# A change to a kernel

A Trainium2 kernel in Tile. Each change is traced through the code before it is run; then its result is given, and at the end why.

## The inputs

From the reference program:

~~~python
D_MODEL = 1024
BATCH = 1
SEQ = 128
DEPTH = 2
DEC_BATCH = 1
DEC_SEQ = 512
PAST_LEN = 256
GRID_W = 64
EPS = 1e-6
N_EVEN = (DEPTH + 1) // 2
N_ODD = DEPTH // 2
SSD_HEADS = 16
SSD_HEAD_DIM = 64
D_SSD = SSD_HEADS * SSD_HEAD_DIM
SSD_GROUPS = 2
SSD_STATE = 64
SSD_CONV_W = 4
SSD_CHUNK = 128
SSD_CONV_CH = D_SSD + 2 * SSD_GROUPS * SSD_STATE
ATT_HEADS = 8
ATT_HALF_DIM = 64
ATT_V_DIM = 2 * ATT_HALF_DIM
D_ATT = ATT_HEADS * ATT_V_DIM
Q_BLOCK = 128
ROPE_THETA = 10000.0
AXIS_ROT_DIM = ATT_HALF_DIM // 2
D_RNN = 1024
RNN_BLOCKS = 16
RNN_BLOCK_W = D_RNN // RNN_BLOCKS
RNN_CONV_W = 4
RG_C = 8.0
D_FF = 2816
FFN_CONV_W = 3
D_IN_EVEN = D_SSD + SSD_CONV_CH + 2 * SSD_HEADS + 3 * D_ATT
D_IN_ODD = 2 * D_RNN
kernel_name = 'hybrid_ssd_diffattn_rglru_dit_step'
~~~

The reference program's inputs, by name, type and shape:

~~~text
x_prompt: float32 [1, 128, 1024]
x_sample: float32 [1, 512, 1024]
c: float32 [1, 1024]
cache_attn_k: float32 [1, 1, 256, 8, 2, 64]
cache_attn_v: float32 [1, 1, 256, 8, 128]
state_ssd_fwd: float32 [1, 1, 16, 64, 64]
state_ssd_bwd: float32 [1, 1, 16, 64, 64]
state_lru_fwd: float32 [1, 1, 1024]
state_lru_bwd: float32 [1, 1, 1024]
c_ctx: float32 [1024]
w_mod: float32 [2, 1024, 6144]
b_mod: float32 [2, 6144]
norm_mix_g: float32 [2, 1024]
norm_ffn_g: float32 [2, 1024]
ssd_attn_w_in: float32 [1, 1024, 5408]
ssd_conv_w: float32 [1, 4, 1280]
ssd_conv_b: float32 [1, 1280]
ssd_a_log: float32 [1, 2, 16]
ssd_dt_bias: float32 [1, 2, 16]
ssd_d: float32 [1, 16]
ssd_norm_g: float32 [1, 1024]
diff_lambda: float32 [1, 4, 64]
diff_norm_g: float32 [1, 128]
ssd_attn_w_out: float32 [1, 2048, 1024]
lru_w_in: float32 [1, 1024, 2048]
lru_conv_w: float32 [1, 4, 1024]
lru_conv_b: float32 [1, 1024]
lru_wa: float32 [1, 2, 16, 64, 64]
lru_ba: float32 [1, 2, 1024]
lru_wx: float32 [1, 2, 16, 64, 64]
lru_bx: float32 [1, 2, 1024]
lru_lambda: float32 [1, 2, 1024]
lru_w_out: float32 [1, 1024, 1024]
ffn_w_up: float32 [2, 1024, 5632]
ffn_conv_w: float32 [2, 3, 5632]
ffn_conv_b: float32 [2, 5632]
ffn_w_down: float32 [2, 2816, 1024]
final_norm_g: float32 [1024]
~~~

## The kernel

This version passes the check below. Parts that the changes do not touch are left out, as marked.

~~~python
import heapq
import math
from contextlib import ExitStack
import concourse.bass as bass
import concourse.tile as tile
from concourse import mybir
from concourse._compat import with_exitstack
F32 = mybir.dt.float32
F32R = mybir.dt.float32r
AF = mybir.ActivationFunctionType
OP = mybir.AluOpType
AX = mybir.AxisListType.X
D = 1024
KD = D // 128
NP = 128
NS = 512
GAP = 2
S0 = NP + GAP
NT = S0 + NS
HALF = 322
OFF = 512 - HALF
EPS = 1e-6
D_FF = 2816
NF = D_FF // 128
HEADS = 8
PAST = 256
SWAP16 = list(range(16, 32)) + list(range(16))
CHUNKS = [(0, NP)] + [(S0 + 128 * i, S0 + 128 * (i + 1)) for i in range(NS // 128)]
STREAMS = ((0, slice(0, NP)), (1, slice(S0, NT)))
HALVES = ((0, HALF), (HALF, NT))
# ... lines 31 to 37 stand in the diff
    def __init__(self, nc, pool, items):
        self.nc, self.pool, self.items = nc, pool, items
        self.loaded = self.parted = self.next = 0
        self.raw, self.parts = {}, {}
        self.n_raw, self.n_part = 3, 3
        self.limit = len(items)
    def pump(self):
        while self.loaded < min(len(self.items), self.parted + self.n_raw, self.limit):
            ap, kt, w = self.items[self.loaded]
            t = self.pool.tile([128, 8, 128], F32, name="wraw", tag="wraw", bufs=self.n_raw)[:, :kt, :w]
            self.nc.sync.dma_start(t, ap.rearrange("(k p) c -> p k c", p=128))
            self.raw[self.loaded] = t
            self.loaded += 1
    def ahead(self):
        self.pump()
        while self.parted < len(self.items) and self.parted < self.next + self.n_part:
            ap, kt, w = self.items[self.parted]
            raw = self.raw.pop(self.parted)
            hi = self.pool.tile([128, 8, 128], F32R, name="whi", tag="whi", bufs=self.n_part)[:, :kt, :w]
            lo = self.pool.tile([128, 8, 128], F32R, name="wlo", tag="wlo", bufs=self.n_part)[:, :kt, :w]
            self.nc.scalar.copy(hi, raw)
            self.nc.gpsimd.tensor_sub(lo, raw, hi.bitcast(F32))
            self.parts[self.parted] = (hi, lo)
            self.parted += 1
            self.pump()
    def get(self):
        if self.next >= self.parted:
            self.ahead()
        p = self.parts.pop(self.next)
        self.next += 1
        return p
class Mods:
    def __init__(self, nc, pool, todo):
        self.nc, self.pool, self.todo = nc, pool, todo
        self.loaded = self.next = 0
        self.raw = {}
        self.n_first, self.first = 0, None
        self.late = None
        self.limit = len(todo)
    def pump(self):
        while self.loaded < self.limit:
            first = self.loaded < self.n_first
            if self.loaded >= (self.next + 16 if first else max(self.next, self.n_first) + 2):
                break
            ap = self.todo[self.loaded][0]
            w = ap.shape[-1]
            pool, n = (self.first, 16) if first else (self.pool, 2)
            t = pool.tile([128, w], F32, name="mraw", tag="mraw", bufs=n)
# ... lines 86 to 99 left out
def tile_hybrid_step(ctx: ExitStack, tc: tile.TileContext, a, o):
# ... lines 101 to 104 left out
    PSUM = bass.MemoryType.PSUM
    const = ctx.enter_context(tc.tile_pool(name="const", bufs=1))
    keep = ctx.enter_context(tc.tile_pool(name="keep", bufs=1))
    wpool = ctx.enter_context(tc.tile_pool(name="weights", bufs=1))
    dpool = ctx.enter_context(tc.tile_pool(name="scratch", bufs=1, space=bass.MemoryType.DRAM))
    ident = const.tile([128, 128], F32, name="ident")
    tri = const.tile([128, 2, 128], F32, name="tri")
    ones = const.tile([128, 128], F32, name="ones")
    zeros = const.tile([128, 32], F32, name="zeros")
    expo = const.tile([128, 8], F32, name="expo")
    X = keep.tile([128, KD, NT], F32, name="X")
# ... lines 116 to 129 left out
    rows("diff_g", vec(a["diff_norm_g"][0]), 1)
# ... lines 131 to 147 left out
    PC = const.tile([128, nblk * 128], F32, name="PC")
    pcol = {}
    def par(name, i=0, n=1):
        return PC[:, pcol[name] + i:pcol[name] + i + n]
# ... lines 152 to 154 left out
    nc.vector.memset(X[:, :, NP:S0], 0.0)
    for t in hhi + hlo:
        nc.scalar.copy(t[:, NP:S0], zeros[:, :GAP])
    modc = [const.tile([128, 2, 48], F32, name=f"modc{l}") for l in range(2)]
    acol = [[const.tile([128, 2, KD], F32, name=f"acol{l}{w}") for w in range(2)] for l in range(2)]
    scp = const.tile([128, KD, 32], F32, name="scp")
    acc_pool = ctx.enter_context(tc.tile_pool(name="acc", bufs=1))
    def fma(out, in0, scalar, in1, op0=OP.mult, op1=OP.add, **kw):
        nc.vector.scalar_tensor_tensor(out, in0, scalar, in1, op0=op0, op1=op1, **kw)
    def make_mod(l, part, kt, half=None):
# ... lines 165 to 185 left out
        def finish(acc):
# ... lines 187 to 191 left out
            bv = par(f"b_mod{l}", i0, n).rearrange("p (j t) -> p j t", t=2)
# ... lines 193 to 195 left out
            if part in (1, 4):
                g = par(("g_mix" if part == 1 else "g_ffn") + str(l), 2 * j0, n)
                for s in range(2):
                    fma(acol[l][part // 4][:, s, 2 * j0:2 * j0 + n], modc[l][:, s, i0:i0 + n], 1.0, g,
                        op0=OP.add, op1=OP.mult)
# ... lines 201 to 262 left out
    def after(n, f):
        heapq.heappush(k.events, (k.clock + n, k.count, f))
        k.count += 1
# ... lines 266 to 285 left out
    def drain(*es):
        until(lambda: not any(e in k.bg for e in es))
# ... lines 288 to 321 left out
    def conv_into(out, ps, cw, cb, ntaps, t, nt):
        left = ntaps // 2
        nc.scalar.activation(out, ps, AF.Identity, scale=par(cw, left * nt + t), bias=par(cb, t))
        for j in range(ntaps):
            s = j - left
            if s < 0:
                fma(out[:, -s:], ps[:, :NT + s], par(cw, j * nt + t), out[:, -s:])
            elif s > 0:
                fma(out[:, :NT - s], ps[:, s:], par(cw, j * nt + t), out[:, :NT - s])
    def square_acc(src, first):
        if first:
            nc.scalar.activation(k.sq, src, AF.Square)
        else:
            t = k.tmp.tile([128, NT], F32, name="sqt", tag=k.sq_tag, bufs=k.n_sqt)
            nc.scalar.activation(t, src, AF.Square)
            nc.vector.tensor_add(k.sq, k.sq, t)
# ... lines 338 to 344 left out
    def rstd_cols():
# ... lines 346 to 349 left out
        nc.vector.tensor_scalar(v, m[:, 0:80:16], 1.0 / D, EPS, op0=OP.mult, op1=OP.add)
# ... lines 351 to 364 left out
    def normed(src, A, B):
        rr = rstd_rows()
        ts = {}
        def low(kt):
            t = ts.pop(kt)
            if kt % 2 or not B:
                (nc.gpsimd if kt % 2 else nc.vector).tensor_sub(hlo[kt], t, hhi[kt].bitcast(F32))
                return
            for s, cols in STREAMS:
                fma(hlo[kt][:, cols], t[:, cols], B(s, kt), hhi[kt][:, cols].bitcast(F32), op0=OP.add, op1=OP.subtract)
        for kt in range(KD):
            t = ts[kt] = k.tmp.tile([128, NT], F32, name="sqt", tag=k.sq_tag, bufs=k.n_sqt)
            if kt % 2 or not B:
                nc.gpsimd.memset(t[:, NP:S0], 0.0)
            for s, cols in STREAMS:
                fma(t[:, cols], rr[s], A(s, kt), src[:, kt, cols], op0=OP.mult, op1=OP.mult)
                if B and kt % 2:
                    nc.scalar.activation(t[:, cols], t[:, cols], AF.Identity, bias=B(s, kt))
                elif B:
                    nc.scalar.activation(hhi[kt][:, cols], t[:, cols], AF.Identity, bias=B(s, kt))
            if kt % 2 or not B:
                nc.scalar.copy(hhi[kt], t)
            if kt:
                low(kt - 1)
        low(KD - 1)
    def modulated(l, which):
        normed(X, lambda s, kt: acol[l][which][:, s, kt:kt + 1],
               lambda s, kt: modc[l][:, s, 24 * which + kt:24 * which + kt + 1])
    def add_gated(ps, n, l, part):
        for s, cols in STREAMS:
            fma(X[:, n, cols], ps[:, cols], modc[l][:, s, 8 * part + n:8 * part + n + 1], X[:, n, cols])
    k.n_sqt, k.sq_tag = 3, "sqt"
    def psum_plan(pool, narrow):
        k.psum = pool
        k.m_tags = ["m", "o"]
        k.narrow = narrow
        k.wide_tag, k.wide_bufs = ("s", 2) if narrow else ("g", 3)
    sctx = ExitStack()
    def small_loads():
        pool = sctx.enter_context(tc.tile_pool(name="state", bufs=1, side="right"))
        dtb = pool.tile([128, 32], F32, name="dtb")
        nega = pool.tile([128, 32], F32, name="nega")
        dcol = pool.tile([128, 8], F32, name="dcol")
        def bcast(ap, n):
            return bass.AP(tensor=ap.tensor, offset=ap.offset, ap=[[0, 128], [1, n]])
        nc.gpsimd.dma_start(dtb, bcast(a["ssd_dt_bias"], 32))
        nc.gpsimd.dma_start(nega, bcast(a["ssd_a_log"], 32))
        for s in range(2):
            d = a["ssd_d"]
            nc.gpsimd.dma_start(dcol[64 * s:64 * s + 64],
                                bass.AP(tensor=d.tensor, offset=d.offset + s, ap=[[0, 64], [2, 8]]))
        ends = []
        for d, nm in enumerate(("state_ssd_fwd", "state_ssd_bwd")):
            t = pool.tile([128, 4, 2, 64], F32, name=f"ends{d}")
# ... lines 419 to 425 stand in the diff
            pool = st.enter_context(tc.tile_pool(name="p0", bufs=1))
            M.first = pool
            crow = pool.tile([16, 128], F32, name="crow")
            nc.sync.dma_start(ident, a["k_const"][:, 0:128])
            nc.sync.dma_start(crow[0:8], vec(a["c"][0]))
            nc.sync.dma_start(crow[8:16], vec(a["c_ctx"]))
            xt = pool.tile([128, 5, D], F32, name="xt")
            for c in range(5):
                nc.sync.dma_start(xt[:, c], a["x_sample"][0, 128 * c - 128:128 * c] if c else a["x_prompt"][0])
            prow = [pool.tile([128, 128], F32, name=f"prow{i}") for i in range(nblk)]
            if total % 128:
                nc.gpsimd.memset(prow[-1], 0.0)
            at = 0
            loads = []
            for name, ap, n in PAR:
                pcol[name] = at
                i = 0
                while i < n:
                    b, r = divmod(at + i, 128)
                    m = min(n - i, 128 - r)
                    loads.append((b, prow[b][r:r + m], ap[i:i + m]))
                    i += m
                at += n
            def param_loads(eng, blocks):
                for b, dst, ap in loads:
                    if b in blocks:
                        eng.dma_start(dst, ap)
            def params(b):
                m = k.psum.tile([128, 512], F32, name="pp", tag="g", bufs=2)
                nc.tensor.transpose(m[:, :128], prow[b], ident)
                nc.vector.tensor_copy(PC[:, 128 * b:128 * b + 128], m[:, :128])
            early_rows = [x for x in loads if x[0] == 0]
            for M.limit in range(4, 16):
                M.pump()
                if early_rows:
                    nc.sync.dma_start(*early_rows.pop(0)[1:])
            M.limit = len(todo)
            M.pump()
            W.limit = 4
            W.pump()
            m = mtile("m")
            nc.tensor.transpose(m[:, :16], crow, ident[:16, :16])
            th = pool.tile([128, 16], F32, name="th")
            nc.scalar.activation(th, m[:, :16], AF.Tanh, scale=0.5)
            s2 = pool.tile([128, 16], F32, name="s2")
            fma(s2, th, 1.0, m[:, :16], op0=OP.add, op1=OP.mult)
            nc.vector.memset(scp, 0.0)
            nc.vector.tensor_scalar(scp[:, :, 0:2], s2.rearrange("p (s k) -> p k s", s=2), 0.5, None, op0=OP.mult)
# ... lines 474 to 476 left out
            def unit_rows(c):
# ... lines 478 to 480 left out
                nc.vector.tensor_mul(xn[:, :, c0:c1], X[:, :, c0:c1], m[:, None, :128].to_broadcast([128, KD, 128]))
            for c, (c0, c1) in enumerate(CHUNKS):
                junk = pool.tile([128, D], F32, name="junk", tag="junk", bufs=1)
                if c % 2:
                    fma(junk, xt[:, c], 1.0, xt[:, c], op0=OP.mult, op1=OP.mult, accum_out=sums[:, c:c + 1])
                else:
                    nc.scalar.activation(junk, xt[:, c], AF.Square, accum_out=sums[:, c:c + 1])
                nc.vector.tensor_scalar(rs[:, c:c + 1], sums[:, c:c + 1], 1.0 / D, EPS, op0=OP.mult, op1=OP.add)
# ... lines 489 to 492 left out
                nc.scalar.copy(X[:, :, c0:c1], g.rearrange("p (k t) -> p k t", k=KD))
# ... lines 494 to 499 left out
            def scaled(kt):
                t = pool.tile([128, NT], F32, name="xs", tag="xs", bufs=2)
                nc.vector.memset(t[:, NP:S0], 0.0)
                for s, cols in STREAMS:
                    A, B = acol[0][0][:, s, kt:kt + 1], modc[0][:, s, kt:kt + 1]
                    nc.scalar.activation(hhi[kt][:, cols], xn[:, kt, cols], AF.Identity, scale=A, bias=B)
                    nc.vector.tensor_scalar(t[:, cols], xn[:, kt, cols], A, B, op0=OP.mult, op1=OP.add)
                (nc.gpsimd if kt in (5, 7) else nc.vector).tensor_sub(hlo[kt], t, hhi[kt].bitcast(F32))
            def blocks():
                for half in range(2):
# ... lines 510 to 512 left out
                    for kt in range(4 * half, 4 * half + 4):
                        scaled(kt)
                    if half == 0:
                        param_loads(nc.sync, range(1, nblk))
                        nc.gpsimd.dma_start(tri, a["k_const"][:, 128:384].rearrange("p (a b) -> p a b", a=2))
                        k.given = small_loads()
                    for kt in range(4 * half, 4 * half + 4):
                        for _ in range(3 * (half == 0)):
                            M.step()
                        yield H[kt]
            out = gemm(blocks(), 2, KD)
            for b in range(1, nblk):
                params(b)
            nc.scalar.dma_start(xd, X)
            return out
    def softplus(pool, out, x, sign, n):
        t = pool.tile([128, 4, n], F32, name="sp", tag="xw", bufs=1)
        ax, e, z, p = [t[:, i] for i in range(4)]
        nc.scalar.activation(ax, x, AF.Abs)
        nc.scalar.activation(e, ax, AF.Exp, scale=-1.0)
        nc.vector.tensor_scalar(ax, e, 2.0, None, op0=OP.add)
        nc.vector.reciprocal(z, ax)
        nc.vector.tensor_mul(z, z, e)
        nc.vector.tensor_mul(ax, z, z)
        nc.vector.tensor_scalar(p, ax, 1.0 / 15, None, op0=OP.mult)
        for c in (13, 11, 9, 7, 5, 3):
            fma(p, p, 1.0 / c, ax, op0=OP.add, op1=OP.mult)
        fma(p, p, 1.0, z, op0=OP.add, op1=OP.mult)
        nc.vector.tensor_scalar(e, x, float(sign), 0.0, op0=OP.mult, op1=OP.max)
        fma(out, p, 2.0, e, op0=OP.mult, op1=OP.add)
    def half_unit(xs, evac, maps=True):
        W.ahead()
        w = W.get()
        for c0, c1 in HALVES:
            ps = k.psum.tile([128, 512], F32, name="gh", tag="g", bufs=2)
            for kt, x in enumerate(xs):
                mm3(ps, wk(w, kt), x, c0, c1, 0, kt == 0, kt == len(xs) - 1)
                tick(1)
            evac(ps[:, :c1 - c0], c0, c1)
        if maps:
            M.step()
        W.ahead()
    lam_init = 0.8 - 0.6 * math.exp(0.0)
    def to_tokens(T, src, t):
        g = wide()
        for c, (c0, c1) in enumerate(CHUNKS):
            nc.tensor.transpose(g[:, 128 * c:128 * c + 128], src[:, c0:c1], ident)
        nc.scalar.copy(T[:, :, 128 * t:128 * t + 128], g[:, :640].rearrange("p (c f) -> p c f", c=5))
# ... lines 561 to 567 stand in the diff
        CT = conv(pool, ps[1], "ssd_cw", "ssd_cb", 4, 9, 10, "CT", 1)
        nc.scalar.activation(BT, BT, AF.Silu)
        nc.scalar.activation(CT, CT, AF.Silu)
        dtT = pool.tile([32, NT], F32, name="dtT", tag="dtT")
        def dt_out(p, c0, c1):
            nc.scalar.copy(dtT[:, c0:c1], p[:32])
        half_unit(H, dt_out)
        dt = pool.tile([128, 160], F32, name="dt")
        acs = pool.tile([128, 160], F32, name="acs")
        wst = pool.tile([128, 160], F32, name="wst")
        cd = pool.tile([128, 5, 2, 8], F32, name="cd")
        Btok = pool.tile([128, 5, 128], F32, name="Btok")
        CBm = pool.tile([128, 5, 2, 2, 128], F32, name="CBm")
        acsT = pool.tile([32, 640], F32, name="acsT", tag="dtT")
        ad = dpool.tile([32, 640], F32, name="ad")
        xtk, zt, Ms, Cs = {}, {}, {}, {}
        k.y_done = 0
        def col(v, c, d, t, h):
            i = 32 * c + 16 * d + 2 * t + h
            return v[:, i:i + 1]
        def prep():
# ... lines 589 to 595 stand in the diff
            nc.vector.tensor_mul(x.rearrange("p (c h) -> p c h", c=5), dt.rearrange("p (c h) -> p c h", c=5),
                                 nega[:, None, :].to_broadcast([128, 5, 32]))
            yield SSD[0]
            m, m2 = mtile(), mtile()
            for c in range(5):
                for d in range(2):
                    q = slice(32 * c + 16 * d, 32 * c + 16 * d + 16)
                    nc.tensor.matmul(m[:, q], tri[:, d], x[:, q], start=True, stop=True)
            nc.tensor.matmul(m2[:, :160], ones, x, start=True, stop=True)
            nc.scalar.copy(acs, m[:, :160])
            nc.vector.tensor_sub(wst, m2[:, :160], acs)
            mv = m2[:, :160].rearrange("p (c d g h) -> p c d g h", c=5, d=2, g=2)
            for g in range(2):
# ... lines 609 to 614 stand in the diff
                t = m[:32, 128 * c:128 * c + 128] if c < 4 else m2[:32, :128]
                nc.tensor.transpose(t, acs[:, 32 * c:32 * c + 32], ident)
            nc.vector.tensor_copy(acsT[:, :512], m[:32])
            nc.vector.tensor_copy(acsT[:, 512:], m2[:32, :128])
            nc.scalar.dma_start(ad, acsT)
            yield SSD[2]
            m, m2 = mtile(), mtile()
            for c, (c0, c1) in enumerate(CHUNKS):
                t = m[:, 128 * c:128 * c + 128] if c < 4 else m2[:, :128]
                nc.tensor.transpose(t, BT[:, c0:c1], ident)
            nc.vector.tensor_copy(Btok[:, :4], m.rearrange("p (c n) -> p c n", c=4))
            nc.vector.tensor_copy(Btok[:, 4], m2[:, :128])
            yield SSD[3]
            for c, (c0, c1) in enumerate(CHUNKS):
                for g in range(2):
                    m = mtile()
                    r = slice(64 * g, 64 * g + 64)
                    nc.tensor.matmul(m[:, :128], BT[r, c0:c1], CT[r, c0:c1], start=True, stop=True)
                    nc.vector.tensor_mul(CBm[:, c, :, g], tri, m[:, None, :128].to_broadcast([128, 2, 128]))
                yield SSD[4]
        def heads(t, d, n, part, c0, nt):
            src = ad[16 * d + 2 * t:16 * d + 2 * t + 2, c0:]
# ... lines 637 to 642 stand in the diff
                es = []
                for d in range(2):
                    e = pool.tile([128, 2, 640], F32, name="E", tag="E", bufs=4)
                    heads(t, d, 128, e, 0, 640)
                    es.append(e)
                pend[t] = es
            load(order[0])
            for i, t in enumerate(order):
                until2 = i - 1
                while k.y_done < until2:
                    yield 1
                es = pend.pop(t)
                if i + 1 < 8:
                    load(order[i + 1])
                for d in range(2):
# ... lines 658 to 671 stand in the diff
                        yield 1
                    cs = []
                    for d in range(2):
                        q = pool.tile([128, 2, 512], F32, name="Cs", tag="Cs", bufs=2)
                        for g in range(2):
                            heads(t + 4 * g, d, 64, q[64 * g:64 * g + 64], 128, 512)
                        cs.append(q)
                    Cs[t] = Cs[t + 4] = cs
                    yield SSD[7]
                    for q in cs:
                        nc.scalar.activation(q, q, AF.Exp)
                        nc.gpsimd.tensor_mul(q, q, CT[:, None, S0:].to_broadcast([128, 2, 512]))
                mm = Ms[t] = pool.tile([128, 2, 640], F32, name="M", tag="M", bufs=2)
                nc.gpsimd.tensor_add(mm, es[0], es[1])
                yield SSD[8]
        def y_terms():
            for i in range(4):
                ts = (i, 4 + i)
                while not k.prepared or any(t not in xtk for t in ts):
                    yield 1
                S = [[None] * 5, [None] * 5]
                ms = []
                for d in range(2):
                    xw = pool.tile([128, 2, 5, 2, 64], F32, name="xw", tag="xw", bufs=1)
                    for j, t in enumerate(ts):
                        w = wst.rearrange("p (c e h) -> p c e h", c=5, e=2)[:, :, d, 2 * t:2 * t + 2, None]
                        nc.vector.tensor_mul(xw[:, j], xtk[t].rearrange("p c (h e) -> p c h e", h=2),
                                             w.to_broadcast([128, 5, 2, 64]))
                    yield SSD[9]
                    m = mtile("o")
                    cs = (0, 1, 2, 3) if d == 0 else (0, 4, 3, 2)
                    for n, c in enumerate(cs):
                        for j in range(2):
                            nc.tensor.matmul(m[64 * j:64 * j + 64, 128 * n:128 * n + 128],
                                             Btok[:, c, 64 * j:64 * j + 64],
                                             xw[:, j, c].rearrange("p h e -> p (h e)"), start=True, stop=True)
                    fin = pool.tile([128, 128], F32, name="fin", tag="fin", bufs=2)
                    nc.scalar.copy(fin, m[:, :128])
                    yield SSD[10]
                    m2 = mtile("m")
                    nc.tensor.transpose(m2[:, :128], ends[d][:, i].rearrange("p g n -> p (g n)"), ident)
                    nc.tensor.transpose(m2[:, 128:256], fin, ident)
                    s = S[d][cs[1]] = pool.tile([128, 128], F32, name="S", tag="S", bufs=12)
                    nc.vector.tensor_copy(s, m2[:, :128])
                    nc.scalar.copy(ends[d][:, i], m2[:, 128:256].rearrange("p (g n) -> p g n", g=2))
                    for n in range(1, 4):
                        c, c2 = cs[n], (cs[n] + 1 if d == 0 else cs[n] - 1)
                        s = S[d][c2] = pool.tile([128, 128], F32, name="S", tag="S", bufs=12)
# ... lines 720 to 723 left out
                    yield SSD[11]
                for g, t in enumerate(ts):
# ... lines 726 to 728 left out
                    yield SSD[12]
                    M_, x, cs = Ms.pop(t), xtk[t], Cs[t]
                    y = wide()
                    for c in range(5):
# ... lines 733 to 742 left out
                        yield SSD[13]
                    fma(X[:, t, :NP], X[:, t, :NP], dcol[:, t:t + 1], y[:, :NP])
                    fma(X[:, t, S0:], X[:, t, S0:], dcol[:, t:t + 1], y[:, NP:640])
                    xtk.pop(t)
                    k.y_done += 1
                    while t not in zt:
                        yield 1
                    nc.vector.tensor_mul(X[:, t], X[:, t], zt.pop(t))
                    k.z_done += 1
                    yield 1
        k.z_done = 0
        k.prepared = False
        jobs = [spawn(mask_terms()), spawn(y_terms())]
        n_x = n_z = 0
        late = None
        def tokens(t):
            g = wide()
            for c, (c0, c1) in enumerate(CHUNKS):
                nc.tensor.transpose(g[:, 128 * c:128 * c + 128], X[:, t, c0:c1], ident)
            x = pool.tile([128, 5, 128], F32, name="xtk", tag="xtk", bufs=4)
            nc.scalar.copy(x, g[:, :640].rearrange("p (c f) -> p c f", c=5))
            xtk[t] = x
        for what, t in plan:
            if what == "x":
                until(lambda: k.y_done >= n_x - 3)
                ps = gemm(H, 1)[0]
                conv_into(X[:, t], ps, "ssd_cw", "ssd_cb", 4, t, 10)
                nc.scalar.activation(X[:, t], X[:, t], AF.Silu)
                n_x += 1
            else:
                until(lambda: k.z_done >= n_z - 1)
                z = pool.tile([128, NT], F32, name="zt", tag="zt", bufs=2)
                def z_out(p, c0, c1):
                    nc.scalar.activation(z[:, c0:c1], p, AF.Silu)
                half_unit(H, z_out)
                zt[t] = z
                n_z += 1
            if late is not None:
                tokens(late)
                late = None
            if what == "x":
                late = t
        drain(*jobs)
        for d, nm in enumerate(("new_ssd_fwd", "new_ssd_bwd")):
            for g in range(2):
                nc.gpsimd.dma_start(o[nm][0, 0, 8 * g:8 * g + 8].rearrange("(j h) p n -> (h p) j n", j=4),
                                    ends[d][:, :, g])
        sctx.close()
    def attention(ctx2, OT):
        pool = k.tmp = ctx2.enter_context(tc.tile_pool(name="att", bufs=1))
        k.n_sqt = 2
# ... lines 794 to 812 stand in the diff
            nc.gpsimd.tensor_mul(sw, sw, rope[:, 1])
            nc.vector.tensor_mul(f, f, rope[:, 0])
            def rotate():
                nc.vector.tensor_add(f, f, sw)
            def split():
                hi = pool.tile([128, NS], F32R, name=nm + "hi", tag=nm + "hi", bufs=2)
                lo = pool.tile([128, NS], F32R, name=nm + "lo", tag=nm + "lo", bufs=2)
                split_into((hi, lo), f, 0, NS)
                setattr(st, nm, (hi, lo))
            after(ATT[0], rotate)
            after(ATT[0] + ATT[1], split)
        def project(h):
            st = Core()
            pk = pool.tile([128, 2, 128], F32, name="pk", tag="pk", bufs=2)
            st.pv = pool.tile([128, 2, 128], F32, name="pv", tag="pv", bufs=2)
            nc.gpsimd.dma_start(pk, a["cache_attn_k"][0, 0, :, h].rearrange("(i p) c d -> p i (c d)", p=128))
            nc.gpsimd.dma_start(st.pv, a["cache_attn_v"][0, 0, :, h].rearrange("(i p) e -> p i e", p=128))
            def keys(fp):
                m = mtile()
                for i in range(2):
                    nc.tensor.transpose(m[:, 128 * i:128 * i + 128], pk[:, i], ident)
                nc.tensor.transpose(m[:, 256:384], fp, ident)
                hi = pool.tile([128, PAST], F32R, name="pkhi", tag="pkhi", bufs=2)
                lo = pool.tile([128, PAST], F32R, name="pklo", tag="pklo", bufs=2)
                split_into((hi, lo), m[:, :PAST], 0, PAST)
                nk = pool.tile([128, 128], F32, name="nk", tag="nk", bufs=2)
                nc.scalar.copy(nk, m[:, 256:384])
                nc.gpsimd.dma_start(o["new_attn_k"][0, 0, :, h].rearrange("t c d -> t (c d)"), nk)
                st.pk = (hi, lo)
            for nm in "qk":
                f = pool.tile([128, NS], F32, name="f", tag="f", bufs=2)
                fp = pool.tile([128, NP], F32, name="fp" + nm, tag="fp" + nm, bufs=2)
                def out(p, c0, c1):
                    if c0 == 0:
                        nc.scalar.copy(fp, p[:, :NP])
                        nc.scalar.copy(f[:, :c1 - S0], p[:, S0:c1])
                    else:
                        nc.scalar.copy(f[:, c0 - S0:], p)
                half_unit(H, out, False)
                until(lambda: k.scored >= h - 1)
                rope_split(st, f, nm)
                setattr(st, nm + "p", fp)
                if nm == "k":
                    after(ATT[2], lambda: keys(fp))
            f = pool.tile([128, NT], F32, name="vf", tag=k.sq_tag, bufs=k.n_sqt)
            def outv(p, c0, c1):
                nc.scalar.copy(f[:, c0:c1], p)
# ... lines 860 to 873 left out
            after(ATT[3], tokens_v)
            after(ATT[3] + ATT[4], last_v)
        def softmax_part(s, p, mx, sm):
            nc.vector.reduce_max(mx, s, axis=AX)
            nc.vector.tensor_scalar(mx, mx, -0.125, None, op0=OP.mult)
            nc.scalar.activation(p, s, AF.Exp, bias=mx, scale=0.125, accum_out=sm)
        def soften(p, sm, n):
            r = pool.tile([128, 2], F32, name="rs", tag="rs", bufs=2)
            nc.vector.reciprocal(r, sm)
            nc.vector.tensor_mul(r[:, 1:2], r[:, 1:2], nlam)
            nc.vector.tensor_scalar(p[0][:, :n], p[0][:, :n], r[:, 0:1], None, op0=OP.mult)
            fma(p[0][:, :n], p[1][:, :n], r[:, 1:2], p[0][:, :n])
# ... lines 886 to 937 left out
        def normalize(on, sq, n):
            w = 128 * n
            v = pool.tile([128, 4], F32, name="ov", tag="ov", bufs=2)
            nc.vector.reduce_sum(v[:, :n], sq[:, :w].rearrange("p (j e) -> p j e", j=n), axis=AX)
            nc.vector.tensor_scalar(v[:, :n], v[:, :n], 1.0 / 128, EPS, op0=OP.mult, op1=OP.add)
            nc.gpsimd.tensor_tensor(v[:, :n], v[:, :n], expo[:, :n], op=OP.pow)
            ov = on[:, :w].rearrange("p (j e) -> p j e", j=n)
            nc.vector.tensor_mul(ov, ov, v[:, :n, None].to_broadcast([128, n, 128]))
        def place(on, n, dst):
            m = mtile()
            for j in range(n):
                nc.tensor.transpose(m[:, 128 * j:128 * j + 128], on[:, 128 * j:128 * j + 128], ident)
            nc.scalar.activation(dst, m[:, :128 * n], AF.Copy, scale=subg)
        sts = []
        k.scored = k.valued = 0
        def attend():
            us = [[h, j] for h in range(HEADS) for j in range(5)]
            todo = {}
            for i in range(len(us) + 4):
                short = i < len(us) and us[i][1] == 4
                if i < len(us):
                    while len(sts) <= us[i][0]:
                        yield 1
                    scores(us[i], 0)
                    yield 1 if short else ATT[5]
                if i in todo:
                    place(*todo.pop(i))
                done = None
                if 2 <= i < len(us) + 2:
                    u = us[i - 2]
                    values(u)
                    if u[1] == 4:
                        k.valued = u[0] + 1
                    if u[1] >= 3:
                        n = 4 if u[1] == 3 else 1
                        dst = OT[:, u[0], S0:] if n == 4 else OT[:, u[0], :NP]
                        done = grab(sts[u[0]].o[:, :128 * n], n)
                    yield 1 if short else ATT[6]
                if i < len(us):
                    scores(us[i], 1)
                    if short:
                        k.scored = us[i][0] + 1
                    yield 1 if short else ATT[7]
                if done:
                    normalize(*done, n)
                    todo[i + 1] = (done[0], n, dst)
                if 1 <= i < len(us) + 1:
# ... lines 985 to 991 stand in the diff
        until(lambda: not k.events)
        normed(X, lambda s, kt: par("ssd_g", kt), None)
        nc.gpsimd.dma_start(X, xd)
        def residual(n, last):
            def out(p, c0, c1):
                for s, cols in STREAMS:
                    b0, b1 = max(c0, cols.start), min(c1, cols.stop)
                    if b0 < b1:
                        fma(X[:, n, b0:b1], p[:, b0 - c0:b1 - c0], modc[0][:, s, 16 + n:17 + n], X[:, n, b0:b1])
            half_unit(H, out)
            if last:
                square_acc(X[:, n], n == 0)
        for n in range(8):
            residual(n, False)
        drain(e)
        for kt in range(KD):
            for s, cols in STREAMS:
                split_into(H[kt], OT[:, kt, cols], cols.start, cols.stop)
        for n in range(8):
            residual(n, True)
        k.n_sqt = 3
    with ExitStack() as ev:
        psum_plan(ev.enter_context(tc.tile_pool(name="ps1", bufs=1, space=PSUM)), True)
        ps = start()
        with ExitStack() as c2:
            ssd(c2, ps)
        evp = ev.enter_context(tc.tile_pool(name="ev", bufs=1))
        OT = evp.tile([128, KD, NT], F32, name="OT")
        with ExitStack() as c2:
            attention(c2, OT)
    def ffn(l, final=None):
        with ExitStack() as st:
            psum_plan(st.enter_context(tc.tile_pool(name=f"psf{l}", bufs=1, space=PSUM)), False)
            pool = k.tmp = st.enter_context(tc.tile_pool(name=f"ffn{l}", bufs=1))
            modulated(l, 1)
            hid, vals = {}, {}
            def up_out(j, gate, ps):
                c = conv(pool, ps, f"ffn_cw{l}", f"ffn_cb{l}", 3, j + NF * gate, 2 * NF, "gc" if gate else "vc", 2)
                if not gate:
                    vals[j] = c
                    return
                nc.scalar.activation(c, c, AF.Silu)
                nc.vector.tensor_mul(c, c, vals.pop(j))
                hi = pool.tile([128, NT], F32R, name="hidh", tag="hidh", bufs=9)
                lo = pool.tile([128, NT], F32R, name="hidl", tag="hidl", bufs=9)
                split_into((hi, lo), c)
                hid[j] = (hi, lo)
# ... lines 1039 to 1044 left out
            def down(c, last):
                xs = [hid.pop(j) for j in range(ffn_starts[c], ffn_starts[c] + FF_CHUNKS[c])]
                for n in range(8):
                    ps = gemm(xs, 1)[0]
                    for s, cols in STREAMS:
                        fma(X[:, n, cols], ps[:, cols], modc[l][:, s, 40 + n:41 + n], X[:, n, cols])
                    if last:
                        square_acc(X[:, n], n == 0)
# ... lines 1053 to 1067 left out
    def odd():
        with ExitStack() as st:
# ... lines 1070 to 1078 left out
            nc.vector.tensor_scalar(cb[hba], par("lru_ba", 0, 16), 0.5, None, op0=OP.mult)
            nc.vector.tensor_scalar(cb[hbx], par("lru_bx", 0, 16), 0.5, None, op0=OP.mult)
            softplus(pool, cb[4], par("lru_lam", 0, 16), -1, 16)
            nc.vector.tensor_scalar(cb[s2], cb[4], -2.0, None, op0=OP.mult)
            nc.vector.tensor_scalar(cb[s4], cb[4], -4.0, None, op0=OP.mult)
            last = pool.tile([128, 2, 8], F32, name="last")
            def col(i, d, t):
                return cols[:, i, d, t:t + 1]
# ... lines 1087 to 1095 left out
            def recur(t, ps):
# ... lines 1097 to 1111 left out
                def product(d, i):
# ... lines 1113 to 1116 left out
                    for c0, c1 in HALVES:
                        ps = mtile()
                        mm3(ps, (v.bh[:, d, i], v.bl[:, d, i]), v.xp, c0, c1, 0, True, True)
                        nc.scalar.activation(w[:, c0:c1], ps[:, :c1 - c0], AF.Tanh, scale=0.5,
                                             bias=col(hba if i == 0 else hbx, d, t))
                def decay(d):
                    t1 = hs[d][0]
                    inv, e = tmp("inv", 2), tmp("e", 4)
                    nc.scalar.activation(inv, t1, AF.Exp, scale=col(s4, d, t), bias=col(s4, d, t))
                    nc.scalar.activation(t1, t1, AF.Tanh, scale=col(s2, d, t), bias=col(s2, d, t))
                    hs[d] += [inv, e]
                def forms(d):
                    t1, t2, inv, e = hs[d]
                    fma(t2, t2, 1.0, xr, op0=OP.add, op1=OP.mult)
                    nc.vector.tensor_scalar(inv, inv, 0.5, 0.5, op0=OP.mult, op1=OP.add)
                    fma(e, t1, 1.0, inv, op0=OP.subtract, op1=OP.mult)
                    fma(inv, e, 2.0, inv, op0=OP.add, op1=OP.mult)
                    nc.gpsimd.tensor_mul(t2, t2, inv)
                    fma(e, t1, 1.0, inv, op0=OP.add, op1=OP.mult)
# ... lines 1136 to 1142 left out
                def scan(d):
                    t1, t2, inv, e = hs[d]
                    if d == 0:
                        nc.vector.tensor_copy(t2[:, S0 - 1:S0], par("h0", t))
                        nc.vector.tensor_tensor_scan(t1, e, t2, 0.0, op0=OP.mult, op1=OP.add)
                        nc.vector.tensor_copy(last[:, 0, t:t + 1], t1[:, NP - 1:NP])
                        return
                    nc.vector.tensor_tensor_scan(t1[:, ::-1], e[:, ::-1], t2[:, ::-1], par("h1", t),
                                                 op0=OP.mult, op1=OP.add)
                    nc.vector.tensor_copy(last[:, 1, t:t + 1], t1[:, 0:1])
                    nc.gpsimd.tensor_add(hs[0][0], hs[0][0], t1)
                def gated():
                    fma(gys[t], hs[0][0], 0.5, gys[t], op0=OP.mult, op1=OP.mult)
                    k.scanned = t + 1
                after(1, blocks)
                after(LRU[0], parts)
                for d in range(2):
                    at = LRU[0] + LRU[1 + d]
                    after(at, lambda d=d: product(d, 0))
                    after(at + 1, lambda d=d: product(d, 1))
                    after(at + 2, lambda d=d: decay(d))
                    at += 2 + LRU[3 + d]
                    after(at, lambda d=d: forms(d))
                after(at + LRU[5], roots)
                after(at + LRU[5] + LRU[6], lambda: scan(0))
                after(at + LRU[5] + LRU[6], lambda: scan(1))
                after(at + LRU[5] + LRU[6] + LRU[7], gated)
            def gelu(t, ps):
# ... lines 1171 to 1173 left out
                nc.vector.tensor_scalar(g, g, c * 0.044715, c, op0=OP.mult, op1=OP.add)
                nc.vector.tensor_mul(g, g, ps)
                after(5, lambda: nc.scalar.activation(g, g, AF.Tanh))
                after(7, lambda: fma(g, g, 1.0, ps, op0=OP.add, op1=OP.mult))
# ... lines 1178 to 1192 left out
            for m in (3, 1, 1, 1, 1, 1):
                for ps in gemm(H, m):
                    add_gated(ps, n, 1, 2)
                    square_acc(X[:, n], n == 0)
# ... lines 1197 to 1210 left out
    with ExitStack() as fin:
# ... lines 1212 to 1214 left out
        def final(n):
            if wait:
                to_tokens(yt, wait[0][1], wait.pop(0)[0])
            if n is None:
                r = rstd_cols()
                for c in range(5):
# ... lines 1221 to 1223 left out
                    else:
                        nc.vector.tensor_scalar(v, v, r[:, c:c + 1], None, op0=OP.mult)
# ... lines 1226 to 1229 left out
            nc.scalar.activation(xg, X[:, n], AF.Copy, scale=par("g_fin", n))
            wait.append((n, xg))
        ffn(1, final)
_INS = ["x_prompt", "x_sample", "c", "cache_attn_k", "cache_attn_v", "state_ssd_fwd", "state_ssd_bwd",
        "state_lru_fwd", "state_lru_bwd", "c_ctx", "w_mod", "b_mod", "norm_mix_g", "norm_ffn_g",
        "ssd_attn_w_in", "ssd_conv_w", "ssd_conv_b", "ssd_a_log", "ssd_dt_bias", "ssd_d", "ssd_norm_g",
        "diff_lambda", "diff_norm_g", "ssd_attn_w_out", "lru_w_in", "lru_conv_w", "lru_conv_b", "lru_wa",
# ... lines 1237 to 1241 left out
def _tables():
    import numpy as np
    i = np.arange(128)
    const = np.concatenate([np.eye(128), i[:, None] <= i[None, :], i[:, None] >= i[None, :]], 1).astype(np.float32)
# ... lines 1246 to 1254 left out
    return {"k_const": const, "k_rope": rope.reshape(128, 2 * NS)}
def kernel(**inputs):
# ... lines 1257 to 1263 left out
    given = {n: _np.ascontiguousarray(inputs[n]) for n in _INS}
    given.update(_tables())
    for name, x in given.items():
# ... lines 1267 to 1274 left out
~~~

## The check

Each version is built for the chip and then run in the instruction-level simulator with its race detector on. The run must end, and the outputs must be finite and agree with the reference within bounds. A version can fail by a data race, a semaphore race, a deadlock, NaN or inf, wrong values, a read of memory that it has not written, or a refusal by the build. The simulator fills memory that was never written with NaN and refuses most reads of bytes that still belong to an earlier tile. Tile gives a tile its slot at its first write; tiles of one tag take their slots in the order in which the code first writes them, while other ready work may be reordered; a deadlock over slots is found when the kernel is built.

## Change 1, to the kernel above

~~~diff
--- before.py
+++ after.py
@@ -31,7 +31,7 @@
 FF_CHUNKS = (5, 5, 4, 4, 4)
 LRU = (9, 9, 27, 3, 10, 7, 8, 6)
 ATT = (3, 2, 6, 5, 3, 3, 2, 3, 2)
-SSD = (28, 6, 5, 5, 3, 3, 3, 4, 3, 7, 2, 2, 4, 1)
+SSD = (28, 6, 5, 4, 4, 3, 3, 5, 3, 7, 2, 2, 4, 3)
 class Core:
     pass
 class Weights:
@@ -419,7 +419,20 @@
             for g in range(2):
                 nc.gpsimd.dma_start(t[:, :, g], a[nm][0, 0, 8 * g:8 * g + 8].rearrange("(j h) p n -> (h p) j n", j=4))
             ends.append(t)
-        return dtb, nega, dcol, ends
+        lp = pool.tile([128, 4, 64], F32, name="lp")
+        d = a["diff_lambda"]
+        nc.gpsimd.dma_start(lp, bass.AP(tensor=d.tensor, offset=d.offset, ap=[[0, 128], [64, 4], [1, 64]]))
+        return dtb, nega, dcol, ends, lp
+    def mix_factors(lp):
+        lv = const.tile([128, 2], F32, name="lv")
+        for i in range(2):
+            fma(lp[:, 2 * i], lp[:, 2 * i], 1.0, lp[:, 2 * i + 1], op0=OP.mult, op1=OP.mult, accum_out=lv[:, i:i + 1])
+        nc.scalar.activation(lv, lv, AF.Exp)
+        k.nlam = const.tile([128, 1], F32, name="nlam")
+        nc.vector.tensor_sub(k.nlam, lv[:, 1:2], lv[:, 0:1])
+        nc.vector.tensor_scalar(k.nlam, k.nlam, -lam_init, None, op0=OP.add)
+        k.subg = const.tile([128, 1], F32, name="subg")
+        nc.vector.tensor_scalar(k.subg, par("diff_g"), 1.0 - lam_init, None, op0=OP.mult)
     xd = dpool.tile([128, KD, NT], F32, name="xd")
     def start():
         with ExitStack() as st:
@@ -561,7 +574,7 @@
     def ssd(ctx2, ps):
         pool = k.tmp = ctx2.enter_context(tc.tile_pool(name="ssd", bufs=1))
         order = [0, 4, 1, 5, 2, 6, 3, 7]
-        dtb, nega, dcol, ends = k.given
+        dtb, nega, dcol, ends, lp = k.given
         nc.scalar.activation(nega, nega, AF.Exp)
         nc.vector.tensor_scalar(nega, nega, -1.0, None, op0=OP.mult)
         BT = conv(pool, ps[0], "ssd_cw", "ssd_cb", 4, 8, 10, "E", 4)
@@ -589,7 +602,7 @@
             m = mtile()
             for c, (c0, c1) in enumerate(CHUNKS):
                 nc.tensor.transpose(m[:, 32 * c:32 * c + 32], dtT[:, c0:c1], ident[:32, :32])
-            x = pool.tile([128, 160], F32, name="dA")
+            x = k.ldt = pool.tile([128, 160], F32, name="dA")
             nc.vector.tensor_add(x.rearrange("p (c h) -> p c h", c=5), m[:, :160].rearrange("p (c h) -> p c h", c=5),
                                  dtb[:, None, :].to_broadcast([128, 5, 32]))
             softplus(pool, dt, x, 1, 160)
@@ -609,6 +622,8 @@
                 nc.scalar.activation(cd[64 * g:64 * g + 64], mv[64 * g:64 * g + 64, :, :, g], AF.Exp)
             nc.scalar.activation(wst, wst, AF.Exp)
             nc.vector.tensor_mul(wst, wst, dt)
+            nc.scalar.activation(x, dt, AF.Ln)
+            nc.vector.tensor_sub(x, x, acs)
             yield SSD[1]
             m, m2 = mtile(), mtile()
             for c in range(5):
@@ -637,6 +652,7 @@
             nc.sync.dma_start(part, bass.AP(tensor=src.tensor, offset=src.offset, ap=[[0, n], [640, 2], [1, nt]]))
         def mask_terms():
             yield from prep()
+            mix_factors(lp)
             k.prepared = True
             pend = {}
             def load(t):
@@ -658,14 +674,13 @@
                     for h in range(2):
                         for c in range(5):
                             v = es[d][:, h, 128 * c:128 * c + 128]
-                            nc.vector.tensor_scalar(v, v, col(acs, c, d, t, h), 0.0, op0=OP.subtract, op1=OP.min)
-                    nc.scalar.activation(es[d], es[d], AF.Exp)
+                            nc.scalar.activation(v, v, AF.Exp, bias=col(k.ldt, c, d, t, h))
                     yield SSD[5]
                 for d in range(2):
                     for h in range(2):
                         for c in range(5):
                             v = es[d][:, h, 128 * c:128 * c + 128]
-                            fma(v, v, col(dt, c, d, t, h), CBm[:, c, d, t // 4], op0=OP.mult, op1=OP.mult)
+                            fma(v, v, col(dt, c, d, t, h), CBm[:, c, d, t // 4], op0=OP.min, op1=OP.mult)
                     yield SSD[6]
                 if i % 2 == 0:
                     while k.y_done < i:
@@ -794,19 +809,7 @@
         k.m_tags = ["m"]
         rope = pool.tile([128, 2, NS], F32, name="rope")
         nc.sync.dma_start(rope, a["k_rope"].rearrange("p (a t) -> p a t", a=2))
-        lp = pool.tile([128, 4, 64], F32, name="lp")
-        d = a["diff_lambda"]
-        nc.gpsimd.dma_start(lp, bass.AP(tensor=d.tensor, offset=d.offset, ap=[[0, 128], [64, 4], [1, 64]]))
-        lv = pool.tile([128, 2], F32, name="lv")
-        ls = pool.tile([128, 64], F32, name="ls")
-        for i in range(2):
-            fma(ls, lp[:, 2 * i], 1.0, lp[:, 2 * i + 1], op0=OP.mult, op1=OP.mult, accum_out=lv[:, i:i + 1])
-        nc.scalar.activation(lv, lv, AF.Exp)
-        nlam = pool.tile([128, 1], F32, name="nlam")
-        nc.vector.tensor_sub(nlam, lv[:, 1:2], lv[:, 0:1])
-        nc.vector.tensor_scalar(nlam, nlam, -lam_init, None, op0=OP.add)
-        subg = pool.tile([128, 1], F32, name="subg")
-        nc.vector.tensor_scalar(subg, par("diff_g"), 1.0 - lam_init, None, op0=OP.mult)
+        nlam, subg = k.nlam, k.subg
         def rope_split(st, f, nm):
             sw = pool.tile([128, NS], F32, name="sw", tag="sw", bufs=2)
             nc.vector.stream_shuffle(sw, f, SWAP16)
@@ -985,7 +988,7 @@
                     flip(us[i - 1])
                     yield 1 if short else ATT[8]
         for t in range(KD):
-            after(2 * t + 1, lambda t=t: square_acc(X[:, t], t == 0))
+            after(5 * t + 8, lambda t=t: square_acc(X[:, t], t == 0))
         e = spawn(attend())
         for h in range(HEADS):
             project(h)
~~~

### Trace

1. The hunks, in order.
- `SSD`: yield counts at indices 3, 4, 7 and 13 change.
- `small_loads`: `lp` [128,4,64] moves to pool `state`. New `mix_factors` writes `lv`, `nlam`, `subg` in `const`, with the product written in place in `lp`.
- `ssd`: unpacks five values from `k.given`.
- `prep`: tile `dA` gets the name `k.ldt` and is overwritten with `Ln(dt) - acs`.
- `mask_terms`: calls `mix_factors(lp)`. The VectorE `subtract, min 0` and the whole-tile Exp become one Exp per block with `bias=col(k.ldt, ...)`. The later `fma` takes `op0=OP.min`.
- `attention`: the lambda block goes, and `nlam, subg` come from `k`.
- `square_acc` events move from `2*t+1` to `5*t+8`.

2. Moved lambda block: is every read preceded by a write? `lp` is filled whole by the DMA, 4 × 64 = 256 floats per partition. For i=0 the `fma` reads `lp[:,0]` and `lp[:,1]` and writes `lp[:,0]`; for i=1 it uses slices 2 and 3. The output equals the first input exactly, both inputs start at partition 0, and `accum_out` fills `lv[:,0]` and `lv[:,1]`. `par("diff_g")` reads `PC`, filled by `params(b)` inside `start()`, which returns before `ssd`. `lam_init` is assigned before `ps = start()`. `sctx.close()` follows `drain(*jobs)`, so `lp` outlives its readers. `const` outlives `attention`. Growth is 1 KiB in `state` plus three tiny tiles; the total cannot be formed from the printed lines.

3. Reuse of `x`: does the overwrite hit a pending reader? The readers are `matmul(m[:, q], tri[:, d], x[:, q])` and `matmul(m2[:, :160], ones, x)`, traced before `activation(x, dt, AF.Ln)`. Tile tracks that write-after-read on the tile. `acs` is written by `nc.scalar.copy(acs, m[:, :160])` earlier. `prep()` finishes before the first `col(k.ldt, ...)`. The highest index is 32·4+16+14+1 = 159, inside 160. The bias is a [128,1] SBUF operand, legal for ScalarE. On ScalarE the `Ln` sits between `Exp` of `wst` and later activations; the Trainium skill, "ScalarE: Activation LUTs", says the back end puts a table load before each activation that needs one, so only time is spent.

4. What `es[d]` holds. `acsT` is `acs` transposed, so row r = 16d+2t+h, column 128c+j holds `acs[j, 32c+r]`. `heads` broadcasts it to all partitions with `[0, n]`. In block (d,h,c), element (p,j) is therefore acs_j, and the column scalar is acs_p.

5. What `acs` is. `x = dt * nega`, with `nega = -exp(a_log)` negative and `dt` a softplus, positive. `tri[:,0]` is `i[:, None] <= i[None, :]`, so acs[m] = sum of x[k] over k ≤ m, falling with m. `tri[:,1]` gives the sum over k ≥ m, rising with m. `CBm[:, c, d]` carries the same `tri`, so for d=0 the entries kept have p ≤ j, where acs_j − acs_p ≤ 0.

6. Is the new formula equal on paper? Old: exp(min(acs_j − acs_p, 0)) · dt_p · CBm. New: min(exp(acs_j − acs_p + ln dt_p), dt_p) · CBm. With a difference ≤ 0 both give dt_p·exp(diff); with a positive difference both give dt_p. The two agree algebraically, so final values differ only by the table error of `Ln` and `Exp`, and by rounding of `ln dt − acs` at the magnitude of acs. That is relative error near 1e-5, too small to suggest wrong values.

7. Does the removed clamp also guard the range? In the old code the argument of Exp was at most 0. Now it is unclamped on the masked side. For d=0, p=127, j=0 the argument is the sum of dt·exp(a_log) over tokens 1 to 127, plus ln dt_127. For d=1, p=0, j=127 the mirror holds. fp32 exp overflows above about 88.7. The threshold is a mean dt·exp(a_log) of about (88.7 − ln dt_p)/127, roughly 0.70 to 0.73 per token. A head with exp(a_log)=8 and mean dt 0.1 gives 127 × 0.8 = 102, which overflows. A head with exp(a_log)=2 and dt 0.05 gives 13, which does not. There are 32 head-directions × 5 chunks = 160 blocks, and one above the threshold is enough. The lines that draw `ssd_a_log` and `ssd_dt_bias` are left out. The code itself sets no bound: the only limit was `op1=OP.min` against 0.0, and it is deleted.

8. Following an overflow. `activation(v, v, AF.Exp, bias=...)` writes +inf into tile `E`. After `yield SSD[5]` the `fma` computes min(inf, dt_p) = dt_p, times `CBm` = 0 there, giving 0. The order of the ops avoids inf·0, so the outputs would stay finite. The inf still exists in SBUF as the result of one instruction and the input of the next, in the first trip (t=0) or whichever head first crosses the threshold. The check counts NaN or inf on the way, not only in an output.

9. `Ln(dt)`: can it give −inf? `softplus` forms e = exp(−|x|) and z = e/(e+2), so dt is zero only where x is below about −87 or lower. With normalised activations projected and biased that is remote. Even then exp(−inf) = 0 matches the old product with dt = 0.

10. Yield counts and slots. Tag `E` keeps `bufs=4`, guarded by `while k.y_done < until2`; `Cs`, `M`, `xtk` and `zt` are guarded by the `y_done` and `z_done` waits, none of them edited. The counts only move trace positions between those guards. Indices up to `SSD[13]` exist in the 14-entry tuple. The removed VectorE op took no slot and carried no guard.

11. Delayed `square_acc`. The events fire at 8, 13, … 43, still in order of t, so t=0 writes `k.sq` first. `until(lambda: not k.events)` stands before `normed(X, ...)` and before `dma_start(X, xd)`, so all eight squares are traced while `X` holds the SSD result. Tag `sqt` has 2 slots shared with `vf`. A square tile is written, added and released in one call. `vf` is allocated, filled over two halves with ticks between, and read by `tokens_v` later; those lines are left out. With head h+1's `vf` two `half_unit` calls away, one slot remains for a square, whose predecessor's readers are already traced. A slot cycle does not follow from the printed lines.

12. Weighing. Ordering, initialisation, indices and legality close in steps 2, 3, 10 and 11. The algebra holds in step 6. The open fault is step 7: Exp now runs on an unclamped positive sum over 127 tokens, and any strongly decaying head sends inf into `E`, independent of schedule. It depends on the input scale, and the following `min` hides it from the outputs, so a pass is a real possibility. A space refusal or a `sqt` slot cycle ranks lower. The forecast is an inf on the way, at the new Exp in `mask_terms`.

Verdict before the run: it produces NaN or inf (chance of passing: 40 in 100).

### Result

The version produced NaN or inf.

~~~text
NonfiniteError: dt.float32@E_1148_set:[[1280, 128], [1, 128]]_acted has 2229 nonfinite elements, 13.604736328125%
~~~

## Trying a fix

Steps 7 and 8 found this: `E_1148` is a tag `E` tile, row 1280 = 2·640, and 2229 of a block's 128·128 elements (13.6%) overflow in the unclamped Exp. The repair can cap the difference at zero before Exp; a ScalarE Relu does so without VectorE.

~~~diff
--- before.py
+++ after.py
@@ -624,5 +624,4 @@
             nc.vector.tensor_mul(wst, wst, dt)
             nc.scalar.activation(x, dt, AF.Ln)
-            nc.vector.tensor_sub(x, x, acs)
             yield SSD[1]
             m, m2 = mtile(), mtile()
@@ -675,5 +674,6 @@
                         for c in range(5):
                             v = es[d][:, h, 128 * c:128 * c + 128]
-                            nc.scalar.activation(v, v, AF.Exp, bias=col(k.ldt, c, d, t, h))
+                            nc.scalar.activation(v, v, AF.Relu, scale=-1.0, bias=col(acs, c, d, t, h))
+                            nc.scalar.activation(v, v, AF.Exp, scale=-1.0, bias=col(k.ldt, c, d, t, h))
                     yield SSD[5]
                 for d in range(2):
~~~

Relu(acs_p − acs_j) is never negative, so Exp receives min(acs_j − acs_p, 0) + ln dt_p, at most ln dt_p, and cannot overflow. The later `OP.min` only trims rounding above dt_p. `acs` is written before any reader, and no tile or slot is added. The remaining risk is a fault after the old stopping point, such as wrong values or a race in the moved `square_acc` or `mix_factors`; the trace closed most of these. Chance of passing: 88 in 100.

The patched version passed the check.

The pass confirms that capping the difference by Relu before Exp removes the overflow, and with it the fault; the patched version was not run on a chip. VectorE stays free of the per-block `tensor_scalar` that the change removed; its `fma` keeps `op0=OP.min`. Given up is the single activation per block, with the subtraction folded into the bias of Exp: each block now takes a Relu and an Exp. `nc.vector.tensor_scalar` before Exp is another place for the clamp. Nor must the cap be zero on the difference: a cap on the whole argument, at or above ln dt_p and below the point where Exp overflows, would also keep the result finite, and the later `min` would still give dt_p. No run tested the Relu pair or the dropped `tensor_sub` alone.

## Why change 1 failed

The check stops on a non-finite activation result, even one that a later instruction absorbs. Before the change, `op0=OP.subtract, op1=OP.min` against `0.0` kept every argument of Exp at or below zero, masked entries included.

Likely only the checker objects: the `fma` turns an inf into dt_p × 0. The Trainium skill, "ScalarE: Activation LUTs", says that exp overflows far on the positive side and that out-of-range inputs are clamped.

The trace in hindsight. Steps 7 and 8 decided it, and both hold: the deleted `min` was the bound, and the inf stood in `E`.

Step 7 rested on left-out lines for the scale of `ssd_a_log` and `ssd_dt_bias`; the run settles that. Step 11 rested on left-out readers of `vf`, step 2 left the space total open, and the error in step 6 was an estimate. The kernel was built, which closes space and the `sqt` slot cycle.

The patched version keeps `mix_factors`, the yield counts and `5 * t + 8`, so the simulator finds no fault there. Step 9 rightly called dt = 0 remote, but for that case it weighed only the final value: by the rule of step 8, a −inf out of `Ln` would itself have stopped the run. The patched version still takes `Ln(dt)` without a guard and passes, so these inputs give no such value.

To carry over. When a clamp is moved from before an Exp to after it, bound the argument on the masked entries too: algebraic equality does not keep the intermediate finite, and the simulator stops on an inf that a later `min` would absorb.
